# A change to a kernel

A Trainium2 kernel in Tile. Each change is traced through the code before it is run; then its result is given, and at the end why.

## The inputs

From the reference program:

~~~python
D_MODEL = 2048
BATCH = 1
SEQ = 256
DEPTH = 1
MEM_LEN = 256
NORM_EPS = 1e-6
DA_HEADS = 8
DA_QK_DIM = 64
DA_V_DIM = 2 * DA_QK_DIM
DA_WIDTH = DA_HEADS * DA_V_DIM
Q_BLOCK = 128
HG_HEADS = 8
HG_DK = 128
HG_DV = 128
HG_WIDTH = HG_HEADS * HG_DV
HG_CHUNK = 64
MIX_WIDTH = DA_WIDTH + HG_WIDTH
DA_Q_COLS = DA_HEADS * 2 * DA_QK_DIM
DA_K_COLS = DA_HEADS * 2 * DA_QK_DIM
DA_V_COLS = DA_WIDTH
HG_KEY_COLS = HG_HEADS * HG_DK
HG_VAL_COLS = HG_HEADS * HG_DV
IN_SIZES = (DA_Q_COLS, DA_K_COLS, DA_V_COLS, HG_KEY_COLS, HG_KEY_COLS, HG_VAL_COLS, HG_VAL_COLS)
IN_COLS = sum(IN_SIZES)
IN_SPLITS = tuple(int(v) for v in np.cumsum(IN_SIZES)[:-1])
REL_BUCKETS = 32
REL_MAX_DIST = 128
CX_HEADS = 4
CX_HEAD_DIM = 128
CX_WIDTH = CX_HEADS * CX_HEAD_DIM
FFN_HIDDEN = ((8 * D_MODEL // 3 + 255) // 256) * 256
HEAD_DIM = 128
ATTN_WIDTH = D_MODEL // 2
ATTN_HEADS = ATTN_WIDTH // HEAD_DIM
POOL_WIDTH = D_MODEL // 2
POOL_WINDOWS = (2, 4, 8, 16)
SUB_BLOCK = 128
LN_EPS = 1e-5
def setup_inputs(seed=0):
    out = dict(first_inputs(seed))
    for name, value in second_inputs(seed + 1).items():
        if name != "x":
            out[name + "_2"] = value
    return out
def setup_inputs(seed=0):
    import zlib
    import numpy as np
    out = dict(_drawn_inputs(seed))
    spreads = {}
    factors = {'mix_post_g': 3.527,
     'cross_pre_g': 4.438,
     'cross_post_g': 4.392,
     'mem_norm_g': 2.893,
     'ffn_pre_g': 3.736,
     'ffn_post_g': 14.5,
     'da_subln_g': 4.234,
     'hg_onorm_g': 5.991,
     'pool_scale_2': 3.954,
     'ln_mix_b_2': 2.693,
     'ln_ff_b_2': 2.769}
    for name, (base, spread) in spreads.items():
        noise = np.random.default_rng([zlib.crc32(name.encode()), seed]).standard_normal(out[name].shape)
        drawn = base * np.exp(spread * noise) if base else spread * noise
        out[name] = __import__('jax').numpy.asarray(drawn.astype(out[name].dtype))
    for name, factor in factors.items():
        out[name] = (out[name] * factor).astype(out[name].dtype)
    return out
~~~

## The kernel

This version passes the check below. Parts that the changes do not touch are left out, as marked.

~~~python
import math
from contextlib import ExitStack
import numpy as np
import concourse.bacc as bacc
import concourse.bass as bass
import concourse.tile as tile
from concourse import bass_utils, mybir
F32 = mybir.dt.float32
F32R = mybir.dt.float32r
BF16 = mybir.dt.bfloat16
I32 = mybir.dt.int32
U8 = mybir.dt.uint8
AF = mybir.ActivationFunctionType
OP = mybir.AluOpType
AX = mybir.AxisListType
PSUM = bass.MemoryType.PSUM
DRAM = bass.MemoryType.DRAM
D = 2048
S = 256
FFN = 5632
FF = 8192
NEG = -1.0e30
RMS_EPS = 1e-6
LN_EPS = 1e-5
ALPHA = 2.0 ** 0.25
LAM_INIT = 0.8 - 0.6 * math.exp(-0.3 * 0)
HP = 5
LEVELS = (32, 16, 8, 4, 2, 1)
WIDE = 4
ORDER = {2: (0,), 1: (4, 8), 0: (12,)}
ORDER_LN = {1: (0, 4), 0: (8, 12)}
# ... lines 32 to 37 stand in the diff
    t = w.reshape(k // 128, 128, n // 128, 128).transpose(2, 1, 0, 3)
    if k == 1024:
        t = t.reshape(n // 256, 2, 128, 8, 128).transpose(0, 2, 1, 3, 4)
    return t.reshape(-1, 128, 2048)
def _rows(w, n0=0, n1=None):
# ... lines 43 to 48 stand in the diff
    w_in2, w1, w2 = a["w_in_2"][0], a["w_ff1_2"][0], a["w_ff2_2"][0]
    col = lambda w, i, n=1024: w[:, i:i + n]
    f = _cols(col(w_in, 3072))
    w = f[:WIDE].reshape(WIDE, 128, 2, 1024).transpose(2, 0, 1, 3).reshape(WIDE, 2, 128, 1024)
    f[:WIDE] = w.transpose(0, 2, 1, 3).reshape(WIDE, 128, 2048)
    u = [
        f, _cols(col(w_in, 4096)), _cols(col(w_in, 0)), _rows(col(w_in, 2048)),
        _cols(col(w_in, 1024)), _rows(col(w_in, 5120)), _rows(col(w_in, 6144)),
        _rows(w_out[:1024]), _rows(w_out[1024:]),
        _cols(w_ckv[:, :512]), _cols(a["w_cq"][0]), _rows(w_ckv[:, 512:]), _rows(a["w_co"][0]),
    ]
    gate_up = np.stack([_rows(w_fi[:, i:i + FFN]).reshape(-1, 4, 128, 2048) for i in (0, FFN)], axis=1)
    starts = np.cumsum((0,) + FFN_PARTS)
    for step in FFN_ORDER:
        p = int(step[1:])
        lo, hi = int(starts[p]), int(starts[p + 1])
        u.append(gate_up[lo // 4:hi // 4].reshape(-1, 128, 2048) if step[0] == "i" else _rows(w_fo[lo * 128:hi * 128]))
    u += [
        _rows(col(w_in2, 2048, 512)), _cols(col(w_in2, 3072)), _cols(col(w_in2, 0)), _cols(col(w_in2, 1024)),
        _rows(col(w_in2, 2560, 512)),
    ]
    wp = a["w_pool_2"][0].reshape(4, 2, 128, 2, 128).transpose(2, 0, 3, 1, 4)
    u.append(wp.reshape(1, 128, 2048))
    u += [
        _rows(col(w_in2, 4096, 4096)), _rows(a["w_branch_pool_2"][0]), _rows(a["w_branch_attn_2"][0]),
        _rows(a["w_out_2"][0]),
    ]
    starts = np.cumsum((0,) + FF_PARTS)
# ... lines 77 to 83 stand in the diff
    n = np.maximum(n, 0)
    nf = np.maximum(n, 1).astype(np.float32)
    large = 16 + (np.log(nf / np.float32(16)) / np.float32(math.log(8.0)) * np.float32(16)).astype(np.int32)
    return np.where(n < 16, n, np.minimum(large, 31))
def _constants():
    c = {}
    c["ident"] = np.eye(128, dtype=np.float32)
    c["flip"] = np.ascontiguousarray(np.eye(128, dtype=np.float32)[::-1])
    dist = 255 - np.arange(384)
    hot = np.zeros((33, 384), np.float32)
    hot[np.where(dist >= 0, _bucket(dist), 32), np.arange(384)] = 1.0
    c["hot"] = hot
    s = np.arange(128)[:, None]
    masks = []
    for m in LEVELS:
        j = np.arange(64)[None, :]
        masks.append((s // (2 * m) == j // m) & (s % (2 * m) < m))
    c["lvmask"] = np.stack(masks, axis=1).astype(np.int32)
    half = np.arange(64, dtype=np.float32) / np.float32(64)
    inv = (np.float32(10000.0) ** (-half)).astype(np.float32)
    c["invf"] = np.concatenate([inv, inv])[:, None].astype(np.float32)
    d = 128 + np.arange(128)[:, None] - np.arange(256)[None, :]
    cnt = ((d >= 0) & (d <= 128)).astype(int) + ((d >= 0) & (d % 4 == 0)) + ((d >= 0) & (d % 16 == 0))
    dil = np.array([NEG, 0.0, math.log(2.0), math.log(3.0)], np.float32)[cnt]
    c["dil"] = np.concatenate([dil[:, 128:], dil], axis=1)
    c["icnt"] = np.stack([1.0 / np.minimum(np.arange(1, S + 1), w) for w in (2, 4, 8, 16)]).astype(np.float32)
    return c
def _host(a):
    a = {k: np.asarray(v) for k, v in a.items()}
    per = lambda v: np.ascontiguousarray(v.reshape(-1, 128).T)
    x, mem = a["x"][0], a["mem"][0]
    kt = lambda t: np.ascontiguousarray(t.T.reshape(16, 128, S).transpose(1, 0, 2))
    ins = {
        "W": _weights(a), "x": x, "xT": kt(x), "mem": mem, "memT": kt(mem),
        "pv": np.concatenate([per(a[k]) for k in (
            "mix_pre_g", "cross_pre_g", "mem_norm_g", "ffn_pre_g", "ln_mix_g_2", "ln_mix_b_2",
            "pool_scale_2", "hg_lb_logits", "da_subln_g", "hg_onorm_g")], axis=1),
        "rows": np.concatenate([a[k] for k in (
            "mix_post_g", "cross_post_g", "ffn_post_g", "ln_mix_g_2", "ln_mix_b_2", "ln_ff_g_2", "ln_ff_b_2")], axis=0),
        "lamv": np.concatenate([a["lambda_q1"], a["lambda_q2"], a["lambda_k1"], a["lambda_k2"]], axis=0),
        "relb": a["rel_bias"], "pos": a["positions_2"],
    }
    ins.update(_constants())
# ... lines 127 to 135 stand in the diff
    def load(self):
        for _ in self.loading():
            pass
    def loading(self):
        j = self.nl
        t = self.wp.tile([128, 1024], F32, tag="w", name=f"w{j}")
        n = 512 if j == 0 else 1024
        for c in range(0, 1024, n):
            self.nc.sync.dma_start(t[:, c:c + n], self.w[j, :, c:c + n])
            if j == 0:
                yield
        self.loaded[j] = t
        self.nl += 1
    def split(self):
        for _ in self.splitting():
            pass
    def splitting(self):
# ... lines 153 to 161 stand in the diff
            h, l = (self.hp.tile([128, 1024], F32R, tag=x, name=f"{x}{j}") for x in ("h", "l"))
        n = 512 if j == 0 else 1024
        for c in range(0, 1024, n):
            s = slice(c, c + n)
            nc.scalar.activation(out=h[:, s], in_=t[:, s], func=AF.Copy)
# ... lines 167 to 172 stand in the diff
        j = self.used
        while self.ns < min(j + ahead + 1, self.total):
            self.split()
        self.used += 1
        return self.done.pop(j)
class Pair:
    def __init__(self, prog, name, nkt):
        self.t = [prog.slot([128, min(4, nkt - i), 2, S], f"{name}{i}", F32R) for i in range(0, nkt, 4)]
    def part(self, i, k, n, t0, t1):
        v = self.t[k // 4][:, k % 4:k % 4 + n, i, t0:t1]
        return v[:, 0] if n == 1 else v
    def H(self, k, n=1, t0=0, t1=S):
        return self.part(0, k, n, t0, t1)
    def L(self, k, n=1, t0=0, t1=S):
        return self.part(1, k, n, t0, t1)
    def both(self, k):
        return self.t[k // 4][:, k % 4].rearrange("p i t -> p (i t)")
class Chain:
    def __init__(self, before, after0, after1, at=None, ahead=0, splits=(), apart=False):
        self.before, self.after, self.at = before, (after0, after1), at or {}
        self.ahead, self.splits, self.apart = ahead, splits, apart
class Prog:
    def __init__(self, ctx, tc, a, out, dbg=None, stop=None):
        self.tc, self.nc, self.a, self.out = tc, tc.nc, a, out
        self.dbg, self.stop = dbg, stop
        pool = lambda name, bufs, **k: ctx.enter_context(tc.tile_pool(name=name, bufs=bufs, **k))
        self.cp = pool("const", 1)
        self.wp = pool("wp", 5)
        self.hp = pool("hp", HP)
        self.s8 = pool("s8", 14)
        self.m4 = pool("m4", 4)
        self.m2 = pool("m2", 4)
# ... lines 205 to 218 stand in the diff
    def slot(self, shape, name="s", dt=F32):
        return self.s8.tile(shape, dt, tag="s8", name=self.nm(name))
    def t4(self, shape, name="a", dt=F32):
        return self.m4.tile(shape, dt, tag="m4", name=self.nm(name))
    def t2(self, shape, name="b", dt=F32):
        return self.m2.tile(shape, dt, tag="m2", name=self.nm(name))
    def t1(self, shape, name="c", dt=F32):
        return self.m1.tile(shape, dt, tag="m1", name=self.nm(name))
    def two(self):
        return self.t4([128, 1024], "h", F32R), self.t4([128, 1024], "l", F32R)
    def pair(self):
        t = self.slot([128, 2, 1024], "hl", F32R)
# ... lines 231 to 240 stand in the diff
            if used and used + e[1] > self.budget:
                continue
            used += e[1]
            e[1] = next(e[0], None)
            if e[1] is None:
                self.bg.remove(e)
    def start(self, g):
        cost = next(g, None)
        if cost is not None:
            self.bg.append([g, cost])
        return g
    def drain(self, *gs, until=None):
        for g in gs:
            while until is None or not until():
                if next(g, None) is None:
                    self.bg = [e for e in self.bg if e[0] is not g]
                    break
    @staticmethod
    def pipe(stages, n, cost=1.0, order=None):
        for t in range(n + len(stages) - 1):
            yield cost
            for si in order or range(len(stages) - 1, -1, -1):
                if 0 <= t - si < n:
                    stages[si](t - si)
    def later(self, f):
        self.late.append(f)
    def finish(self):
        last, self.last = self.last, []
        for f in last:
            f()
    def settle(self):
        late, self.late = self.late, []
        for f in late:
            f()
    def cols(self, xp, nkt, ntiles, evac, ready=None, wide=0, wider=False):
        mm = self.nc.tensor.matmul
        held, ps = [], {}
        def flush():
            while held and (ready is None or ready()):
                j = held.pop(0)
                p = ps.pop(j)
                evac(j, p if wider else p[:, :S])
        halves = [(j, k8) for j in range(ntiles) for k8 in range(0, nkt, 8)]
        halves[:2 * wide] = [(j, k8) for k8 in (0, 8) for j in range(wide)]
        for j, k8 in halves:
            if k8 == 0:
                ps[j] = self.bank() if j == 3 and (wide or held) else self.acc()
            o = ps[j] if wider else ps[j][:, :S]
            pre = self.pre if j == 0 else {}
            h, l = self.stream.half(0 if pre else self.stream.AHEAD)
            h = h.rearrange("p (k c) -> p k c", c=128)
            l = l.rearrange("p (k c) -> p k c", c=128)
            for k in range(8):
                kt = k8 + k
                if kt in pre:
                    pre[kt]()
                if wider:
                    if kt:
                        mm(o[:, :S], l[:, k], xp.H(kt), start=False, stop=False)
                    mm(o, h[:, k], xp.both(kt), start=kt == 0, stop=kt == nkt - 1)
                    if not kt:
                        mm(o[:, :S], l[:, k], xp.H(kt), start=False, stop=False)
                    continue
                mm(o, h[:, k], xp.H(kt), start=kt == 0, stop=False)
                mm(o, h[:, k], xp.L(kt), start=False, stop=False)
                mm(o, l[:, k], xp.H(kt), start=False, stop=kt == nkt - 1)
            self.settle()
            if (k8 == 0 and (nkt == 16 or j % 2 == 0) or self.often) and not pre:
                self.tick()
                flush()
            if k8 + 8 == nkt:
                self.pre = {}
                held.append(j)
# ... lines 314 to 320 stand in the diff
        n = len(halves) - (lead if chain else 0)
        if chain:
            for i in range(HP, lead + chain.ahead):
                stream.other[stream.used + n + i] = self.two if i < HP + 2 else self.pair
            for i in range(lead, lead + chain.ahead):
                stream.slow.add(stream.used + n + i)
        ps = {}
        def run(cb, k2, hl, tb, part=(0, 1)):
            two = chain and (cb, tb) == (ncb - 1, 1)
            if k2 == 0 and part[0] == 0:
                ps[cb, tb] = (self.acc(), self.bank()) if two else (self.acc(),)
            h, l = hl
            n = 512 // len(ps[cb, tb])
            for i, o in enumerate(ps[cb, tb]):
                if i not in part:
                    continue
                o, c = o[:, :n], slice(i * n, i * n + n)
                for k in range(2):
                    kt = k2 + k
                    xh, xl = xp.H(kt, 1, tb * 128, tb * 128 + 128), xp.L(kt, 1, tb * 128, tb * 128 + 128)
                    mm(o, xh, h[:, k, c], start=kt == 0, stop=False)
                    mm(o, xh, l[:, k, c], start=False, stop=False)
                    mm(o, xl, h[:, k, c], start=False, stop=kt == nkt - 1)
        def done(cb, tb):
            p = ps.pop((cb, tb))
            n = 512 // len(p)
            for i, o in enumerate(p):
                evac(cb * 512 + i * n, tb, o[:, :n])
        def view(hl):
            return [t.rearrange("p (k c) -> p k c", c=512) for t in hl]
        first = []
        for tb in range(2 if lag else 0):
            for i in range(lag):
                if tb == 0:
                    first.append(view(stream.half(2)))
                self.pre.pop((tb, i), lambda: None)()
                run(*halves[i], first[i], tb)
                if tb and i % 2:
# ... lines 359 to 364 stand in the diff
            for tb in range(2):
                run(cb, k2, hl, tb)
            self.settle()
            if i % 2 == 0 or self.often:
                self.tick()
            if k2 == nkt - 2:
                for tb in range(2):
                    done(cb, tb)
        if not chain:
            return
        hls = []
        chain.before()
        for tb in range(2):
            for i in range(lead):
                if tb == 0:
                    hls.append(view(stream.half(min(stream.AHEAD, lead - 1 - i + chain.ahead))))
                cb, k2 = halves[n + i]
                if chain.apart and (cb, tb) == (ncb - 1, 1):
                    break
                if tb and lead - 1 - i in chain.at:
                    chain.at[lead - 1 - i]()
                run(cb, k2, hls[i], tb)
                if tb and i in chain.splits:
                    stream.split()
                if k2 == nkt - 2:
                    done(cb, tb)
            if chain.apart and tb:
                for j in range(2):
                    for i in range(lead - nkt // 2, lead):
# ... lines 394 to 399 stand in the diff
    def sum2(self, out, ps):
        nc = self.nc
        t = self.t1([128, S], "sum")
        nc.scalar.activation(out=t, in_=ps[:, S:], func=AF.Copy)
        nc.vector.tensor_tensor(t if out is None else out, ps[:, :S], t, OP.add)
        return t if out is None else out
    def sum2_times(self, out, ps, r):
        t = self.sum2(None, ps)
        self.nc.vector.tensor_tensor(out, t, r, OP.mult)
    def split_later(self, v, h, l):
        self.later(lambda: self.split2(v, h, l))
    def split_scaled(self, v, g, h, l):
        self.nc.scalar.activation(out=h, in_=v, func=AF.Copy, scale=g)
        self.nc.vector.scalar_tensor_tensor(out=l, in0=v, scalar=g, in1=h.bitcast(F32), op0=OP.mult, op1=OP.subtract)
    def rsqrt(self, v, n, scale, eps, y=None):
        nc = self.nc
        y = self.sm(n, "r") if y is None else y
# ... lines 417 to 433 left out
    def square_sum(self, v, acc):
        junk = self.junk
        n = v.free_size() if callable(getattr(v, "free_size", None)) else v.free_size
        self.nc.scalar.activation(out=junk[:, :n], in_=v, func=AF.Square, accum_out=acc)
    def diag(self, r):
        d = self.t1([128, 2, 128], "dg")
        for tb in range(2):
            self.nc.vector.tensor_scalar(out=d[:, tb], in0=self.ident, scalar1=r[:, tb:tb + 1], scalar2=None, op0=OP.mult)
        return d
    def across(self, d, name="rbc"):
        nc = self.nc
        ps = self.bank()
        for tb in range(2):
            nc.tensor.matmul(ps[:, tb * 128:(tb + 1) * 128], self.ones, d[:, tb], start=True, stop=True)
        o = self.rb.tile([128, S], F32, tag="rb", name=self.nm(name))
        nc.vector.tensor_copy(o, ps[:, :S])
        return o
    def row(self, i, name="row"):
        t = self.slot([128, D], name)
# ... lines 453 to 455 left out
    def dump(self, name, t):
        if self.dbg is not None and name in self.dbg:
# ... lines 458 to 473 left out
    def setup(self):
# ... lines 475 to 481 left out
        xraw = [self.slot([128, 8, S], "xraw") for _ in range(2)]
        def x_in(k0, k1):
            nc.sync.dma_start(xraw[k0 // 8][:, k0 % 8:(k1 - 1) % 8 + 1], a["xT"][:, k0:k1])
        x_in(0, 2)
        first = self.stream.loading()
        next(first)
        x_in(2, 4)
        next(first)
        x_in(4, 8)
        next(first, None)
        for _ in range(3):
            self.stream.load()
        x_in(8, 12)
        x_in(12, 16)
        self.stream.load()
        self.warm(11)
        nc.scalar.activation(out=self.sm(1), in_=self.ones[:, :1], func=AF.Copy)
        self.eps = {}
        for e in (RMS_EPS, LN_EPS):
            self.eps[e] = cp.tile([128, 1], F32, name=self.nm("eps"))
# ... lines 502 to 508 left out
        first = self.stream.splitting()
        for kt in range(16):
# ... lines 511 to 533 left out
        ps = self.acc()
# ... lines 535 to 580 left out
        rb = self.st.tile([33, 8], F32, tag="st", name=self.nm("relb"))
# ... lines 582 to 589 left out
        ps = self.bank()
# ... lines 591 to 609 left out
    def mixer(self):
# ... lines 611 to 617 left out
            def f(j, ps):
                nc.vector.tensor_tensor(t[:, j], ps, rb(), OP.mult)
            return f
        def ev_nat(t, func=AF.Copy):
            def f(c, tb, ps):
                nc.scalar.activation(out=t[:, tb, c:c + 512], in_=ps, func=func, scale=self.rx[:, tb:tb + 1])
# ... lines 624 to 639 left out
        def ev_k(j, ps):
            nc.vector.tensor_tensor(k[:, j], ps, rb(), OP.mult)
            if j == 1:
                self.drain(bias)
                self.da = self.start(self.da_gen(q, k, v_t, o_pair))
        self.cols(self.xT, 16, 8, ev_k)
        self.drain(hg, until=lambda: self.levels_done)
# ... lines 647 to 655 left out
        self.drain(self.da)
        mn = [self.slot([128, D], "mn") for _ in range(2)]
        for tb in range(2):
# ... lines 659 to 665 left out
        self.drain(hg)
        self.x = [self.slot([128, D], "x") for _ in range(2)]
        for tb in range(2):
# ... lines 669 to 671 left out
        self.hT = Pair(self, "hT", 16)
# ... lines 673 to 675 left out
        self.drain(memg)
        self.spreading = self.start(self.beside(pieces, self.rxx))
    def ev_post(self, y, g, ss, add=True):
        nc = self.nc
        def f(c0, tb, ps):
            n = ps.shape[1]
            c = slice(c0, c0 + n)
            if add:
                t = self.t2([128, n], "ysum")
                nc.vector.tensor_tensor(t, ps, y[tb][:, c], OP.add)
            else:
                t = ps
            i = c0 // 256
            self.square_sum(t, ss[:, tb, i:i + 1])
            if n == 512:
                nc.vector.memset(ss[:, tb, i + 1:i + 2], 0.0)
            times = lambda: nc.vector.tensor_tensor(y[tb][:, c], t, g[:, c], OP.mult)
            if n == 512:
                times()
            else:
                self.last.append(times)
        return f
    def da_gen(self, q, k, v, o_pair):
# ... lines 699 to 701 left out
        st = {}
# ... lines 703 to 712 left out
        def part(t, qb):
# ... lines 714 to 765 left out
        def s7(h):
# ... lines 767 to 772 left out
    def head_out(self, o_t, ss, p, g, gate=None):
# ... lines 774 to 787 left out
        def ev(qb):
# ... lines 789 to 792 left out
    def hg_gen(self, fg, qg, rb):
# ... lines 794 to 836 left out
        kt = self.slot([128, 2, 4, S], "kt")
        nc.gpsimd.memset(kt, 0.0)
        at = self.slot([128, 8, S], "attnT")
        nc.gpsimd.memset(at, 0.0)
        items = [(gr, lv) for gr in range(2) for lv in (64,) + LEVELS + ("x",)]
        st, ax, dg, ob = {}, {}, {}, {}
        def view(t, gr, m):
            return t[:, 4 * gr:4 * gr + 4].rearrange("p h (n u m) -> p (h n) u m", u=2, m=m)
        def s0(i):
# ... lines 846 to 868 left out
            ev = e.rearrange("p (u n m) -> p u n m", u=2, m=lv)
# ... lines 870 to 876 left out
        def s1(i):
# ... lines 878 to 893 left out
            ev = e.rearrange("p (u n m) -> p u n m", u=2, m=lv)
# ... lines 895 to 971 left out
    def mem_gen(self, mn):
# ... lines 973 to 980 left out
        for c in range(2):
            raw = self.slot([128, 8, S], "memraw")
            nc.gpsimd.dma_start(raw, self.a["memT"][:, 8 * c:8 * c + 8])
            yield 0.0
            for k in range(8):
                kt = 8 * c + k
# ... lines 987 to 996 left out
    def ln_of(self, tb):
        nc = self.nc
        mv, nm = self.sm(2), self.sm(1)
# ... lines 1000 to 1012 left out
    def layer(self, g, b):
# ... lines 1014 to 1019 left out
        def up(tb, k, n):
            c = slice(k * 128, (k + n) * 128)
            t = x[tb][:, c]
            rs, mean, set_nm, nm = r[tb]
# ... lines 1024 to 1032 left out
    def spread(self, update, xp, g=None):
# ... lines 1034 to 1041 left out
        def ev(tb, k, n):
# ... lines 1043 to 1056 left out
    def chain(self, pieces, order, ahead=3, late=False, stats=None, lagged=False):
        prep, up, tr, ev = pieces
# ... lines 1059 to 1063 left out
            def f():
                for i in ks:
                    tr(0, i, 4)
                for i in ks:
                    if i < 12 or not late:
                        ev(0, i, 4)
            return f
        g = []
        def step(j):
            def f():
                if 0 < j < 7:
                    tr(1, 2 * j + 2, 2)
                ev(1, 2 * j, 2)
                if j < 6:
                    up(1, 2 * j + 4, 2)
                if j == 7:
                    if g:
                        next(g[0])
                    for _ in range(4 - ahead):
                        self.stream.split()
# ... lines 1084 to 1098 left out
        def piece(k, more=None):
            def f():
                tr(1, k, 4)
                ev(1, k, 4)
                if more is not None:
                    up(1, more, 4)
                if more == 12 and stats is not None:
                    self.stats = self.start(self.norm_gen(self.x, stats))
# ... lines 1107 to 1126 left out
    def beside(self, pieces, stats):
        _, up, tr, ev = pieces
# ... lines 1129 to 1159 left out
    def cross(self):
        nc = self.nc
        hT = self.hT
# ... lines 1163 to 1166 left out
        self.drain(self.spreading, until=lambda: self.spread_done)
# ... lines 1168 to 1170 left out
        at = [None]
        held = [self.slot([128, 8, S], "pTc"), False]
# ... lines 1173 to 1186 left out
        held[1] = True
        self.drain(at[0])
# ... lines 1189 to 1192 left out
        self.hT = Pair(self, "hT", 16)
        self.rowsmm(o_pair, 4, 4, self.ev_post(y, g, ss, add=False), self.chain(self.spread(self.residual(y, ss), self.hT, self.ffn_pre), ORDER, late=True, stats=self.rxx, lagged=True))
    def attn(self, q, k, v, nh, scale, mask, p, held=None):
        nc = self.nc
        st = {}
# ... lines 1198 to 1200 left out
        parts = [(qb, n, offs[qb], slice(offs[qb], offs[qb] + n * 128)) for qb, n in blocks]
# ... lines 1202 to 1249 left out
    def ffn(self):
        nc = self.nc
        hT = self.hT
        self.dump("x2", self.x[1])
        y = [self.slot([128, D], "yf") for _ in range(2)]
        hid = {}
        g = self.row(2)
        ss = self.cp.tile([128, 2, 8], F32, tag="ss", name="ss2")
        last = len(FFN_PARTS) - 1
        for step in FFN_ORDER:
            p = int(step[1:])
            nt = FFN_PARTS[p]
# ... lines 1262 to 1269 left out
            def ev(c, tb, ps, p=p):
# ... lines 1271 to 1276 left out
    def ev_glu(self, hp):
        nc = self.nc
        sg = {}
        def f(c0, tb, ps):
            r = self.rxx[:, tb:tb + 1]
            blk, up = divmod(c0 // 512, 2)
            if not up:
                self.drain(self.stats)
                sg[tb] = self.t2([128, 512], "sg")
                nc.scalar.activation(out=sg[tb], in_=ps, func=AF.Silu, scale=r)
                return
            t = sg.pop(tb)
            nc.vector.scalar_tensor_tensor(out=t, in0=ps, scalar=r, in1=t, op0=OP.mult, op1=OP.mult)
            self.turn_later(t, hp, 4 * blk, tb)
        return f
    def turn_later(self, t, hp, k, tb):
        def tr():
            ps = self.bank()
            for i in range(4):
                self.nc.tensor.transpose(ps[:, i * 128:(i + 1) * 128], t[:, i * 128:(i + 1) * 128], self.ident)
            self.later(lambda: self.split2(
                ps.rearrange("p (k t) -> p k t", k=4), hp.H(k, 4, tb * 128, tb * 128 + 128), hp.L(k, 4, tb * 128, tb * 128 + 128)))
        def wait():
            self.later(tr)
        self.later(wait if tb else tr)
# ... lines 1302 to 1347 left out
    def pool_gen(self, u, pp, ic):
        nc = self.nc
        for g in range(4):
# ... lines 1351 to 1361 left out
            nc.vector.tensor_tensor(src, src, ug, OP.subtract)
            self.split2(src, pp.H(2 * g, 2), pp.L(2 * g, 2))
    def mixer2(self):
        nc, a = self.nc, self.a
        cst = self.t4([128, 2 * S + 384], "cs")
# ... lines 1367 to 1374 left out
            def f(j, ps):
                self.sum2(t[:, j], ps)
            return f
        v = self.slot([128, 2, 1024], "v2")
        def ev_v(c0):
            def f(c, tb, ps):
                nc.scalar.activation(out=v[:, tb, c0:c0 + 512], in_=ps, func=AF.Copy)
            return f
        self.rowsmm(xT, 16, 1, ev_v(0), lag=4)
        u = self.slot([128, 8, S], "u")
        self.cols(xT, 16, 8, ev_to(u), wider=True)
        self.dump("u2", u)
        self.drain(rp)
        ic = self.t4([128, 4, S], "ic")
# ... lines 1389 to 1392 left out
        q, k = self.slot([128, 8, S], "q2"), self.slot([128, 8, S], "k2")
# ... lines 1394 to 1398 left out
        self.rowsmm(xT, 16, 1, ev_v(512))
        self.often = False
        self.drain(rq, rk, pg)
        self.dump("q2", q)
        op = Pair(self, "oat", 8)
        at = self.start(self.attn(q, k, v, 8, 128 ** -0.5, dil, op))
        po = Pair(self, "pout", 8)
        mm = nc.tensor.matmul
        for g in range(4):
            if g % 2 == 0:
                wh, wl = (t.rearrange("p (g j k c) -> p g j k c", g=2, j=2, k=2) for t in self.stream.half())
            ps = self.acc() if g % 2 else self.bank()
            for j in range(2):
                o = ps[:, j * S:(j + 1) * S]
                for kk in range(2):
                    kt = 2 * g + kk
                    mm(o, wh[:, g % 2, j, kk], pp.H(kt), start=kk == 0, stop=False)
                    mm(o, wh[:, g % 2, j, kk], pp.L(kt), start=False, stop=False)
                    mm(o, wl[:, g % 2, j, kk], pp.H(kt), start=False, stop=kk == 1)
            for j in range(2):
                nt = 2 * g + j
                nc.scalar.activation(out=po.H(nt), in_=ps[:, j * S:(j + 1) * S], func=AF.Copy, scale=self.pool_scale[:, nt:nt + 1])
            for j in range(2):
                nt = 2 * g + j
                nc.vector.scalar_tensor_tensor(
                    out=po.L(nt), in0=ps[:, j * S:(j + 1) * S], scalar=self.pool_scale[:, nt:nt + 1], in1=po.H(nt).bitcast(F32),
                    op0=OP.mult, op1=OP.subtract)
        self.tick()
        ga, gp = {}, {}
        def ev_gate(ts, name):
            def f(c, tb, ps):
                i = c // 1024
                if i not in ts:
                    ts[i] = self.slot([128, 2, 1024], name)
                nc.scalar.activation(out=ts[i][:, tb, c % 1024:c % 1024 + 512], in_=ps, func=AF.Sigmoid)
# ... lines 1434 to 1436 left out
        self.rowsmm(xT, 16, 4, ev_gate(ga, "ga"))
        self.drain(at)
        self.rowsmm(xT, 16, 4, ev_gate(gp, "gp"))
# ... lines 1440 to 1442 left out
        self.rowsmm(po, 8, 4, ev_yp)
        mg = Pair(self, "mg", 16)
        def ev_ya(c, tb, ps):
            t = of(ga, c, tb)
            nc.vector.tensor_tensor(t, ps, t, OP.mult)
            nc.vector.tensor_tensor(t, t, of(gp, c, tb), OP.add)
            self.turn_later(t, mg, c // 128, tb)
        self.rowsmm(op, 8, 4, ev_ya)
        self.bn = self.cp.tile([128, 2, 8, 6], F32, tag="bn", name="bn0")
        def ev_mix(c, tb, ps):
            t = self.x[tb][:, c:c + ps.shape[1]]
            nc.vector.scalar_tensor_tensor(out=t, in0=t, scalar=ALPHA, in1=ps, op0=OP.mult, op1=OP.add)
            self.moments(c, tb, ps.shape[1])
        self.hT = Pair(self, "hT2", 16)
        self.rowsmm(mg, 16, 4, ev_mix, self.chain(self.spread(self.layer(self.row(3), self.row(4)), self.hT), ORDER_LN, ahead=2, lagged=True))
# ... lines 1458 to 1464 stand in the diff
            p = int(step[1:])
            nt = FF_PARTS[p]
            if step[0] == "i":
                hid[p] = Pair(self, "hid2", nt)
                def ev(c, tb, ps, hp=hid[p]):
                    t = self.t2([128, 512], "sq")
                    nc.scalar.activation(out=t, in_=ps, func=AF.Relu)
                    def square():
# ... lines 1473 to 1479 stand in the diff
                if p == 0:
                    nc.vector.scalar_tensor_tensor(out=t, in0=t, scalar=ALPHA, in1=ps, op0=OP.mult, op1=OP.add)
                else:
                    nc.vector.tensor_tensor(t, ps, t, OP.add)
                if p == last:
                    self.moments(c, tb, ps.shape[1])
            if p < last:
                self.rowsmm(hid.pop(p), nt, 4, ev)
        g, b = self.row(5), self.row(6)
        def out(tb):
            r, mean, set_nm, nm = self.ln_of(tb)
            set_nm()
            cut = lambda i: slice(i * 512, (i + 1) * 512)
            def add(i, eng):
                t = x[tb][:, cut(i)]
                eng.tensor_tensor(t, t, b[:, cut(i)], OP.add)
                (nc.scalar if tb and eng is nc.gpsimd else nc.sync).dma_start(self.out[tb * 128:(tb + 1) * 128, cut(i)], t)
            def norm(i, eng):
                t = x[tb][:, cut(i)]
                if eng is nc.vector:
                    eng.tensor_scalar(out=t, in0=t, scalar1=r, scalar2=nm, op0=OP.mult, op1=OP.add)
                else:
                    eng.activation(out=t, in_=t, func=AF.Identity, scale=r, bias=nm)
            def times(i, eng):
                t = x[tb][:, cut(i)]
                eng.tensor_tensor(t, t, g[:, cut(i)], OP.mult)
            if tb == 0:
                for i in range(4):
                    norm(i, nc.scalar)
                    times(i, nc.vector)
                    add(i, nc.gpsimd)
                return
            ps = [self.acc() if i % 2 else self.bank() for i in range(4)]
            def part(eng, i, v, w, op, to=None):
                eng.tensor_tensor(x[tb][:, cut(i)] if to is None else to, v, w[:, cut(i)], op)
            nc.vector.tensor_scalar(out=ps[0], in0=x[tb][:, cut(0)], scalar1=r, scalar2=nm, op0=OP.mult, op1=OP.add)
            for i in (1, 2, 3):
                nc.scalar.activation(out=ps[i], in_=x[tb][:, cut(i)], func=AF.Identity, scale=r, bias=nm)
            part(nc.vector, 0, ps[0], g, OP.mult)
            add(0, nc.gpsimd)
            part(nc.vector, 1, ps[1], g, OP.mult)
            add(1, nc.gpsimd)
            part(nc.vector, 2, ps[2], g, OP.mult, ps[2])
            part(nc.vector, 3, ps[3], g, OP.mult, ps[3])
            for i in (2, 3):
                part(nc.vector, i, ps[i], b, OP.add)
                nc.sync.dma_start(self.out[tb * 128:(tb + 1) * 128, cut(i)], x[tb][:, cut(i)])
        self.rowsmm(hid.pop(last), FF_PARTS[last], 4, ev, Chain(self.root, lambda: out(0), lambda: out(1), apart=True))
# ... lines 1528 to 1532 left out
def kernel(**arrays):
    ins = _host(arrays)
    nc = bacc.Bacc("TRN2", target_bir_lowering=False, num_devices=1)
    a = {k: nc.dram_tensor(k, v.shape, mybir.dt.from_np(v.dtype), kind="ExternalInput").ap() for k, v in ins.items()}
# ... lines 1537 to 1540 left out
    return np.asarray(res.results[0]["out"]).reshape(1, S, D)
~~~

## The check

Each version is built for the chip and then run in the instruction-level simulator with its race detector on. The run must end, and the outputs must be finite and agree with the reference within bounds. A version can fail by a data race, a semaphore race, a deadlock, NaN or inf, wrong values, a read of memory that it has not written, or a refusal by the build. The simulator fills memory that was never written with NaN and refuses most reads of bytes that still belong to an earlier tile. Tile gives a tile its slot at its first write; tiles of one tag take their slots in the order in which the code first writes them, while other ready work may be reordered; a deadlock over slots is found when the kernel is built.

## Change 1, to the kernel above

~~~diff
--- before.py
+++ after.py
@@ -32,6 +32,7 @@
 FFN_PARTS = (8, 8, 8, 8, 4, 8)
 FFN_ORDER = ("i0", "i1", "o0", "i2", "o1", "i3", "o2", "i4", "o3", "i5", "o4", "o5")
 FF_PARTS = (8,) * 8
+SEQ = "NSNNSNNN"
 FF_ORDER = ("i0", "i1", "o0", "i2", "o1", "i3", "o2", "i4", "o3", "i5", "o4", "i6", "o5", "i7", "o6", "o7")
 def _cols(w):
     k, n = w.shape
@@ -43,6 +44,18 @@
     k, n = w.shape
     t = w.reshape(k // 512, 4, 128, n // 512, 512).transpose(3, 0, 2, 1, 4)
     return t.reshape(-1, 128, 2048)
+def _seven(w):
+    u = []
+    for p, s in enumerate(SEQ):
+        t = w[256 * p:256 * p + 256].reshape(2, 128, 2, 512)
+        if s == "N":
+            u.append(t.transpose(1, 2, 0, 3).reshape(128, 2048))
+        else:
+            u.append(np.stack([t[0, :, 1], t[0, :, 0], t[1, :, 0], t[1, :, 1]], axis=1).reshape(128, 2048))
+    return np.stack(u)
+def _fours():
+    parts = [16 * i for i, s in enumerate(FF_ORDER) if s[0] == "i" and s != "i0"]
+    return [i + 2 * p - 16 * len(FF_ORDER) for i in parts for p, s in enumerate(SEQ) if s == "S"]
 def _weights(a):
     w_in, w_out = a["w_in"][0], a["w_out"][0]
     w_ckv, w_fi, w_fo = a["w_ckv"][0], a["w_ffn_in"][0], a["w_ffn_out"][0]
@@ -77,7 +90,10 @@
     for step in FF_ORDER:
         p = int(step[1:])
         lo, hi = int(starts[p]), int(starts[p + 1])
-        u.append(_rows(w1[:, lo * 128:hi * 128]) if step[0] == "i" else _rows(w2[lo * 128:hi * 128]))
+        if step[0] == "o":
+            u.append(_rows(w2[lo * 128:hi * 128]))
+        else:
+            u.append((_seven if p else _rows)(w1[:, lo * 128:hi * 128]))
     w = np.concatenate(u, axis=0)
     return w.reshape(-1, 128, 2, 1024).transpose(0, 2, 1, 3).reshape(-1, 128, 1024)
 def _bucket(n):
@@ -127,9 +143,16 @@
     return {k: np.ascontiguousarray(v) for k, v in ins.items()}
 class Stream:
     AHEAD = 4
-    def __init__(self, nc, w, wp, hp):
-        self.nc, self.w, self.wp, self.hp = nc, w, wp, hp
-        self.total = w.shape[0]
+    def __init__(self, nc, w, wp, hp, t4, fours):
+        self.nc, self.w, self.wp, self.hp, self.t4 = nc, w, wp, hp, t4
+        self.halves = w.shape[0]
+        self.units, j = [], 0
+        fours = {self.halves + i for i in fours}
+        while j < self.halves:
+            self.units += [(j, i) for i in range(4)] if j in fours else [(j, None)]
+            j += 2 if j in fours else 1
+        self.total = len(self.units)
+        self.four = None
         self.loaded, self.done, self.used = {}, {}, 0
         self.other, self.slow = {}, set()
         self.nl = self.ns = 0
@@ -153,9 +176,13 @@
         nc, j = self.nc, self.ns
         if j >= self.total:
             return
-        while self.nl < min(j + 5, self.total):
+        raw, part = self.units[j]
+        while self.nl < min(raw + 5, self.halves):
             self.load()
-        t = self.loaded.pop(j)
+        if part is not None:
+            self.splitting4(j, raw, part)
+            return
+        t = self.loaded.pop(raw)
         if j in self.other:
             h, l = self.other[j]()
         else:
@@ -167,6 +194,28 @@
             (nc.gpsimd if j in self.slow else nc.vector).tensor_tensor(l[:, s], t[:, s], h[:, s].bitcast(F32), OP.subtract)
             if j == 0:
                 yield
+        self.done[j] = (h, l)
+        self.ns += 1
+    def splitting4(self, j, raw, part):
+        nc = self.nc
+        h, l = (self.hp.tile([128, 1024], F32R, tag=x, name=f"{x}{j}") for x in ("h", "l"))
+        if part == 0:
+            a, b = self.loaded.pop(raw), self.loaded.pop(raw + 1)
+            s, t = self.t4([128, 1024], "s"), self.t4([128, 1024], "t")
+            self.four = a, b, s, t
+        a, b, s, t = self.four
+        lo, hi = slice(0, 512), slice(512, 1024)
+        v, n = (b, s, t, a[:, hi])[part], 512 if part == 3 else 1024
+        nc.scalar.activation(out=h[:, :n], in_=v, func=AF.Copy)
+        if part == 0:
+            nc.vector.tensor_tensor(s[:, lo], a[:, hi], a[:, lo], OP.subtract)
+            nc.vector.tensor_tensor(s[:, hi], b[:, hi], a[:, lo], OP.subtract)
+        if part == 1:
+            nc.vector.tensor_tensor(t[:, lo], b[:, hi], s[:, lo], OP.add)
+            nc.vector.tensor_tensor(t[:, hi], b[:, lo], t[:, lo], OP.subtract)
+        nc.vector.tensor_tensor(l[:, :n], v, h[:, :n].bitcast(F32), OP.subtract)
+        if part == 3:
+            self.four = None
         self.done[j] = (h, l)
         self.ns += 1
     def half(self, ahead=AHEAD):
@@ -205,14 +254,14 @@
         self.m1 = pool("m1", 5)
         self.st = pool("st", 12)
         self.rb = pool("rb", 2)
-        self.pa = pool("pa", 3, space=PSUM)
-        self.pb = pool("pb", 5, space=PSUM)
+        self.ps = pool("ps", 1, space=PSUM)
+        self.turn, self.held = {"pa": 0, "pb": 0}, set()
         self.dp = pool("dr", 1, space=DRAM)
         self.n = 0
         self.bg, self.late, self.last, self.pre = [], [], [], {}
         self.budget, self.often = 3.0, False
         self.q_ready = self.levels_done = False
-        self.stream = Stream(self.nc, a["W"], self.wp, self.hp)
+        self.stream = Stream(self.nc, a["W"], self.wp, self.hp, self.t4, _fours())
     def nm(self, s):
         self.n += 1
         return f"{s}_{self.n}"
@@ -231,10 +280,19 @@
         return t[:, 0], t[:, 1]
     def sm(self, n, name="d", dt=F32):
         return self.st.tile([128, n], dt, tag="st", name=self.nm(name))
+    def at_bank(self, i, name):
+        return self.ps.tile([128, 512], F32, tag=f"b{i}", name=self.nm(name))
+    def next_bank(self, name, ids):
+        while True:
+            i = ids[self.turn[name] % len(ids)]
+            self.turn[name] += 1
+            if i not in self.held:
+                return self.at_bank(i, name)
+            assert not self.held.issuperset(ids)
     def acc(self):
-        return self.pa.tile([128, 512], F32, tag="pa", name=self.nm("pa"))
+        return self.next_bank("pa", (0, 1, 2))
     def bank(self):
-        return self.pb.tile([128, 512], F32, tag="pb", name=self.nm("pb"))
+        return self.next_bank("pb", (3, 4, 5, 6, 7))
     def tick(self):
         used = 0.0
         for e in list(self.bg):
@@ -314,7 +372,7 @@
                 flush()
         self.settle()
         assert not held
-    def rowsmm(self, xp, nkt, ncb, evac, chain=None, lead=7, lag=0):
+    def rowsmm(self, xp, nkt, ncb, evac, chain=None, lead=7, lag=0, begin=None):
         mm = self.nc.tensor.matmul
         stream = self.stream
         halves = [(cb, k2) for cb in range(ncb) for k2 in range(0, nkt, 2)]
@@ -359,6 +417,8 @@
                     stream.split()
                     self.tick()
         assert not self.pre or not lag
+        if begin is not None:
+            begin()
         for i in range(lag, n):
             cb, k2 = halves[i]
             hl = view(stream.half(min(stream.AHEAD, len(halves) - 1 - i) if chain else stream.AHEAD))
@@ -394,6 +454,88 @@
                         run(*halves[n + i], hls[i], tb, (j,))
                     evac((ncb - 1) * 512 + j * 256, tb, ps[ncb - 1, tb][j][:, :256])
             chain.after[tb]()
+    def seven_gen(self, xp, box):
+        nc = self.nc
+        ps = [p for p, s in enumerate(SEQ) if s == "S"]
+        t = self.slot([128, len(ps), 2, 4, 128], "seven", F32R)
+        for i, p in enumerate(ps):
+            yield 1.9
+            w = self.t4([128, 2, 4, 128], "s7")
+            a = w[:, 0].rearrange("p (k x) t -> p k (x t)", k=2)
+            s = w[:, 1]
+            nc.vector.tensor_tensor(a, xp.H(2 * p, 2).bitcast(F32), xp.L(2 * p, 2).bitcast(F32), OP.add)
+            a11, a21, a12, a22 = a[:, 0, :128], a[:, 0, 128:], a[:, 1, :128], a[:, 1, 128:]
+            nc.vector.scalar_tensor_tensor(out=s[:, 0], in0=a21, scalar=-1.0, in1=a22, op0=OP.mult, op1=OP.subtract)
+            nc.vector.scalar_tensor_tensor(out=s[:, 1], in0=s[:, 0], scalar=-1.0, in1=a11, op0=OP.mult, op1=OP.subtract)
+            nc.vector.tensor_tensor(s[:, 2], a11, a21, OP.subtract)
+            nc.vector.tensor_tensor(s[:, 3], a12, s[:, 1], OP.subtract)
+            yield 0.7
+            self.split2(s, t[:, i, 0], t[:, i, 1])
+        box.append(t)
+    def seven(self, xp, st, out, ids, more):
+        nc, mm, stream = self.nc, self.nc.tensor.matmul, self.stream
+        last = len(SEQ) - 1
+        last_s = SEQ.rindex("S")
+        self.held |= set(ids)
+        c = {(tb, nb): self.at_bank(ids[2 * tb + nb], "pc") for tb in range(2) for nb in range(2)}
+        begun, m = set(), {}
+        def prod(o, a, w, end=False):
+            (ah, al), (wh, wl) = a, w
+            first = id(o) not in begun
+            begun.add(id(o))
+            mm(o, ah, wh, start=first, stop=False)
+            mm(o, ah, wl, start=False, stop=False)
+            mm(o, al, wh, start=False, stop=end)
+        def tok(kt, tb):
+            return tuple(f(kt, 1, tb * 128, tb * 128 + 128) for f in (xp.H, xp.L))
+        si = 0
+        for p, s in enumerate(SEQ):
+            if s == "N":
+                for nb in range(2):
+                    h, l = (v.rearrange("p (k c) -> p k c", c=512) for v in stream.half())
+                    for tb in range(2):
+                        for k in range(2):
+                            prod(c[tb, nb], tok(2 * p + k, tb), (h[:, k], l[:, k]), p == last and k == 1)
+                    self.settle()
+                self.tick()
+                continue
+            if si == 0:
+                while self.late:
+                    self.settle()
+                self.held |= set(more)
+                m = {i: self.at_bank(b, "pm") for i, b in zip((5, 7, 6, 1), more)}
+            sum_ = lambda i: (st[:, si, 0, i], st[:, si, 1, i])
+            cut = lambda i: slice(512 * i, 512 * i + 512)
+            k0, end = 2 * p, p == last_s
+            for pair in (((c[0, 0], tok(k0 + 1, 0)), (c[0, 1], sum_(3))), ((m[5], sum_(0)), (m[7], sum_(2))),
+                         ((m[6], sum_(1)), (c[1, 0], tok(k0 + 1, 1))), ((m[1], tok(k0, 0)),)):
+                h, l = stream.half()
+                for i, (o, a) in enumerate(pair):
+                    prod(o, a, (h[:, cut(i)], l[:, cut(i)]), end and any(o is b for b in m.values()))
+                self.settle()
+            self.tick()
+            si += 1
+            if not end:
+                continue
+            u = {i: self.t2([128, 512], f"u{i}") for i in (1, 2, 4, 5)}
+            def shared1():
+                nc.scalar.activation(out=u[1], in_=m[1], func=AF.Copy)
+                nc.vector.tensor_tensor(u[2], m[6], u[1], OP.add)
+                nc.vector.tensor_tensor(u[4], m[5], u[2], OP.add)
+                self.later(shared2)
+            def shared2():
+                nc.vector.tensor_tensor(u[2], m[7], u[2], OP.add)
+                nc.vector.tensor_tensor(u[5], m[5], u[2], OP.add)
+            self.later(shared1)
+        assert not self.late
+        self.held -= set(more)
+        for (tb, nb), t in (((0, 0), u[1]), ((0, 1), u[4]), ((1, 0), u[2]), ((1, 1), u[5])):
+            nc.vector.tensor_tensor(t, c[tb, nb], t, OP.add)
+        self.held -= set(ids)
+        for i, ((tb, nb), t) in enumerate((((0, 0), u[1]), ((0, 1), u[4]), ((1, 0), u[2]), ((1, 1), u[5]))):
+            out(i, tb, nb, t)
+    def wait_later(self, n, f):
+        self.later(f if n == 0 else lambda: self.wait_later(n - 1, f))
     def split2(self, v, h, l):
         self.nc.scalar.activation(out=h, in_=v, func=AF.Copy)
         self.nc.vector.tensor_tensor(l, v, h.bitcast(F32), OP.subtract)
@@ -1458,7 +1600,7 @@
     def ff2(self):
         nc, x = self.nc, self.x
         hT = self.hT
-        hid = {}
+        hid, sg, st = {}, [], []
         self.bn = self.cp.tile([128, 2, 8, 6], F32, tag="bn", name="bn1")
         last = len(FF_PARTS) - 1
         for step in FF_ORDER:
@@ -1473,7 +1615,17 @@
                         nc.vector.tensor_tensor(t, t, t, OP.mult)
                         self.turn_later(t, hp, c // 128, tb)
                     self.later(square)
-                self.rowsmm(hT, 16, nt // 4, ev, lag=4 if p == 0 else 0)
+                if p == 0:
+                    self.rowsmm(hT, 16, nt // 4, ev, lag=4, begin=lambda: sg.append(self.start(self.seven_gen(hT, st))))
+                    continue
+                self.drain(sg[0])
+                def relu2(i, tb, nb, t, hp=hid[p]):
+                    def f():
+                        nc.scalar.activation(out=t, in_=t, func=AF.Relu)
+                        nc.scalar.activation(out=t, in_=t, func=AF.Square)
+                        self.turn_later(t, hp, 4 * nb, 0)
+                    self.wait_later(i, f)
+                self.seven(hT, st[0], relu2, (3, 4, 5, 6), (0, 1, 2, 7))
                 continue
             def ev(c, tb, ps, p=p):
                 t = x[tb][:, c:c + ps.shape[1]]
~~~

### Trace

1. The hunks, in order.
   - `SEQ = "NSNNSNNN"`: a new constant.
   - `_seven`, `_fours`, `_weights`: reorder `w1` for i1 to i7 and list which raw halves form groups of four.
   - `Stream.__init__`: units `(raw, part)`, `halves`, and `total` now counting units.
   - `splitting`, `splitting4`: tags h and l (5 slots), `wp` (5), `m4` (4).
   - PSUM: pools `pa` and `pb` become tags b0 to b7, one buffer each, taken in rotation, with a `held` set.
   - `rowsmm`: a `begin` callback after the lag part.
   - `seven_gen`, `seven`, `wait_later`: one s8 slot, m4 and m2 tiles, eight banks.
   - `ff2`: i0 keeps `rowsmm`; i1 to i7 use `seven` with `relu2`.

2. Weight counts. One i step is 1024 columns by 2048 rows. `_seven` gives 8 units of [128,2048], so 16 halves, and an o step gives 8 units, also 16. `_fours` uses `16 * i + 2 * p - 16 * len(FF_ORDER)`, and FF comes last in `u`, so the negative offsets land on the right halves. S at p=1 replaces raw halves 2 and 3 by four units, and `seven` draws four halves for an S and two for an N. The counts agree.

3. Do raw loads keep up in `splitting4`? At part 0 `nl` reaches raw+5, so raw and raw+1 are both loaded before `self.loaded.pop(raw), self.loaded.pop(raw + 1)`. Parts 1 to 3 keep the same raw and load nothing more. The next unit is raw+2, whose loads go up to raw+6 and reuse the slots of raw and raw+1, both last read by part 3 or earlier in the code. Five slots suffice.

4. Contents of the four units. An S stacks B12, B11, B21, B22, so a = (B12, B11) and b = (B21, B22). Part 0 gives b. s = (B11-B12, B22-B12). t[lo] = B22+B11-B12, and t[hi] = B21 minus that. Part 3 writes only 512 columns of h and l, and its pair has one entry, reading `cut(0)`. Nothing unwritten is read there.

5. Token sums. `a` is [128, 2, 256] with k first, so a11 is kt 2p of block 0 and a21 the same kt of block 1. s0 = -(a21+a22), s1 = a21+a22-a11, s2 = a11-a21, s3 = a12-s1. Products: c00 gets a12·B21; c01 gets s3·B22; m5 = s0·(B11-B12); m7 = s2·(B22-B12); m6 = s1·t[lo]; c10 gets a22·t[hi]; m1 = a11·B11. These are the seven Winograd products with consistent signs. Then u1 = m1, u4 = m1+m6+m5, u2 = m1+m6+m7 and u5 = u2+m5, added to c00, c01, c10 and c11. The algebra is right.

6. Accumulation flags. `begun` marks each bank by `id(o)`, and the tiles stay alive in `c` and `m`, so ids do not repeat. c starts at p=0 and stops at p=7, k=1; m starts at p=1 and stops at p=4. Each group has its own bank, so the Trainium skill's PSUM rule that a first matmul clears `has_written` over the whole bank harms no neighbour. Each vector add takes one PSUM input.

7. Can `next_bank` run out? In i1, ids 3 to 6 are held, so `bank()` yields 7 only. Two squares are left from i0. At p=0, nb0 runs the squares and nb1 runs the block 0 transpose into bank 7. At si==0, `while self.late: self.settle()` finishes the rest before 0, 1, 2 and 7 are held. From there to release the printed lines queue only `shared1` and `shared2`, which take no bank and run in the two settles of p=5, so `assert not self.late` holds. What background generators might remain is not printed.

8. Fixed rotation against a free pool: could a long-held tile stall a tag? In `rowsmm` with a chain, the second accumulator holds one pb bank while transposes rotate through the others. A transpose landing on it would wait for the evacuation. The bodies of `hg_gen`, `attn` and `chain` that hold banks are left out, so nothing further is decided here.

9. Slots. s8 in ff2 from i1 on: x 2, hT 4, st 1, two hid pairs 4, rows 2, so at most 13 of 14. m2: four u tiles fill four slots and are freed by their transposes in the following o step. m4: s and t per S, two S per step. `seven_gen` first reads hT in a tick after `run` has read kt 8 and 9 of both blocks, and `self.drain(sg[0])` completes st before i1.

10. Hand-over in `relu2`. `out(i, tb, nb, t)` is called for i=0..3 with (tb,nb) = (0,0), (0,1), (1,0), (1,1). Inside, `f` runs Relu, Square, then `self.turn_later(t, hp, 4 * nb, 0)`. Does the last argument only choose a delay? `turn_later(self, t, hp, k, tb)` does use it in `self.later(wait if tb else tr)`, but also in `hp.H(k, 4, tb * 128, tb * 128 + 128)` and the matching `hp.L`. It is therefore the destination token block.

11. Run it for hid[1]. i=0 writes kt 0 to 3, tokens 0 to 127. i=1 writes kt 4 to 7, tokens 0 to 127. i=2 has tb=1, k=0 and writes kt 0 to 3, tokens 0 to 127 again, over block 0. i=3 does the same for kt 4 to 7. Columns 128 to 255 of H and L in both tiles of hid[1] get no write. Does anything else write them? hid[1] is `Pair(self, "hid2", nt)`, a fresh pair from s8, and `relu2` with `hp=hid[p]` is its only writer for p > 0.

12. The reader. o1 calls `rowsmm` on hid[1], and `for tb in range(2): run(cb, k2, hl, tb)` takes `xp.H(kt, 1, tb * 128, tb * 128 + 128)`. At tb=1 and kt=0 that is columns 128 to 255. The s8 slots have served many earlier tiles, so those bytes still belong to an earlier tile, and the simulator refuses the read. The same holds for o2 to o7. The i0 path passes the real `tb` through `square`, so o0 is unaffected.

13. Weighing. The algebra, stream units, flags and slots close. The fault at steps 10 to 12 is certain on every schedule: block 1 of the hidden activations for parts 1 to 7 is never stored, and o1 reads it. The wrong values of block 0 would appear only at the output, later than that read. The bank rotation is a lesser, undecided risk of deadlock. The forecast is a refused read of unwritten bytes in the first matmul of o1 on token block 1.

Verdict before the run: it reads memory that it has not written, or goes out of bounds (chance of passing: 3 in 100).

### Result

The version deadlocked.

~~~text
DeadlockException: Deadlock detected!
Tile pa_389_5740 (needed by I-5741, InstMatmult from kernel.py::399) is waiting for a slot of tag 'b2' of pool 'ps' (bufs=1); all of that tag's slots are held by pa_379_5658.
Tile w184_5931 (needed by I-5932, InstDMACopy from kernel.py::167) is waiting for a slot of tag 'w' of pool 'wp' (bufs=5); all of that tag's slots are held by w179_5694, w180_5709, w181_5721, w182_5735, w183_5919.
If the tiles on a line above must be live at the same time, raise bufs= for their tag or give some of them another tag.
  line 1690, in kernel: with tile.TileContext(nc) as tc:
~~~

## Trying a fix

`pa_389` waits in `rowsmm` for tag b2, held by `pa_379`. The `w182` name dates it: splitting half 178 loads it, asked for by half 174. The `w_co` product owns halves 168 to 175, so `pa_379` is `ps[0, 1]`, opened at 168 before the lead part, and `pa_389` is `ps[3, 0]`. The tb=0 pass also takes `ps[1, 0]` and `ps[2, 0]`; `ps[0, 1]` is completed only in the tb=1 pass. `ids[self.turn[name] % len(ids)]` names b2 again on the third acc, though b0 frees. The w line follows behind it. A repair needs any-free-slot allocation, as in pa and pb; `seven` needs exactly their 3 and 5 buffers, so its held set can go. The token-block slip of steps 10 to 12 lies behind this and is mended too.

~~~diff
--- before.py
+++ after.py
@@ -255,6 +255,6 @@
         self.st = pool("st", 12)
         self.rb = pool("rb", 2)
-        self.ps = pool("ps", 1, space=PSUM)
-        self.turn, self.held = {"pa": 0, "pb": 0}, set()
+        self.pa = pool("pa", 3, space=PSUM)
+        self.pb = pool("pb", 5, space=PSUM)
         self.dp = pool("dr", 1, space=DRAM)
         self.n = 0
@@ -281,17 +281,8 @@
     def sm(self, n, name="d", dt=F32):
         return self.st.tile([128, n], dt, tag="st", name=self.nm(name))
-    def at_bank(self, i, name):
-        return self.ps.tile([128, 512], F32, tag=f"b{i}", name=self.nm(name))
-    def next_bank(self, name, ids):
-        while True:
-            i = ids[self.turn[name] % len(ids)]
-            self.turn[name] += 1
-            if i not in self.held:
-                return self.at_bank(i, name)
-            assert not self.held.issuperset(ids)
     def acc(self):
-        return self.next_bank("pa", (0, 1, 2))
+        return self.pa.tile([128, 512], F32, tag="pa", name=self.nm("pa"))
     def bank(self):
-        return self.next_bank("pb", (3, 4, 5, 6, 7))
+        return self.pb.tile([128, 512], F32, tag="pb", name=self.nm("pb"))
     def tick(self):
         used = 0.0
@@ -473,10 +464,9 @@
             self.split2(s, t[:, i, 0], t[:, i, 1])
         box.append(t)
-    def seven(self, xp, st, out, ids, more):
+    def seven(self, xp, st, out):
         nc, mm, stream = self.nc, self.nc.tensor.matmul, self.stream
         last = len(SEQ) - 1
         last_s = SEQ.rindex("S")
-        self.held |= set(ids)
-        c = {(tb, nb): self.at_bank(ids[2 * tb + nb], "pc") for tb in range(2) for nb in range(2)}
+        c = {(tb, nb): self.bank() for tb in range(2) for nb in range(2)}
         begun, m = set(), {}
         def prod(o, a, w, end=False):
@@ -503,6 +493,5 @@
                 while self.late:
                     self.settle()
-                self.held |= set(more)
-                m = {i: self.at_bank(b, "pm") for i, b in zip((5, 7, 6, 1), more)}
+                m = {5: self.acc(), 7: self.acc(), 6: self.acc(), 1: self.bank()}
             sum_ = lambda i: (st[:, si, 0, i], st[:, si, 1, i])
             cut = lambda i: slice(512 * i, 512 * i + 512)
@@ -529,8 +518,6 @@
             self.later(shared1)
         assert not self.late
-        self.held -= set(more)
         for (tb, nb), t in (((0, 0), u[1]), ((0, 1), u[4]), ((1, 0), u[2]), ((1, 1), u[5])):
             nc.vector.tensor_tensor(t, c[tb, nb], t, OP.add)
-        self.held -= set(ids)
         for i, ((tb, nb), t) in enumerate((((0, 0), u[1]), ((0, 1), u[4]), ((1, 0), u[2]), ((1, 1), u[5]))):
             out(i, tb, nb, t)
@@ -1624,7 +1611,7 @@
                         nc.scalar.activation(out=t, in_=t, func=AF.Relu)
                         nc.scalar.activation(out=t, in_=t, func=AF.Square)
-                        self.turn_later(t, hp, 4 * nb, 0)
+                        self.turn_later(t, hp, 4 * nb, tb)
                     self.wait_later(i, f)
-                self.seven(hT, st[0], relu2, (3, 4, 5, 6), (0, 1, 2, 7))
+                self.seven(hT, st[0], relu2)
                 continue
             def ev(c, tb, ps, p=p):
~~~

With free-slot tags, `ps[3, 0]` takes a freed pa slot while `ps[0, 1]` stays open, as before change 1. In `seven`, c takes four of five pb buffers, m takes three pa and the last pb after the pending transposes are settled. Passing `tb` fills both token blocks and delays the last split to about the eighth settle, inside the sixteen of the next o step. The remaining risk is a slot or numerical fault in ff2, never reached so far. Chance of passing: 77 in 100.

The patched version passed the check.

The patched version passes: the build no longer deadlocks and the values agree; it was not run on a chip. It cures the fault and keeps the seven products, giving up fixed bank numbers and `assert not self.held.issuperset(ids)`. The `tb` hunk was not tested alone. "A repair needs any-free-slot allocation" is too strict: putting the bank of the open `ps[0, 1]` into `held` until it is evacuated would make the rotation pass over b2 to b0, but that was not tried. Dating by `w182` rests on `ahead` reaching `Chain` in left-out lines, and "The w line follows behind it" is likely only. No other printed place needs mending.

## Why change 1 failed

The deciding rules are one slot per tag, from `pool("ps", 1, space=PSUM)`, first writes of one tag in code order, as the check states, and the written order that `with tc.manual_schedule():` keeps on every engine. Under that written order an accumulator opened in the rotation therefore needs the matmuls of the previous one on its tag to come earlier in the code. Before the change, the three slots of tag "pa" protected these lines: a new accumulator took whichever slot was free.

The second fault has its own rule: the last argument of `turn_later` chooses the token columns written through `hp.H` and `hp.L`, besides the delay.

On a chip. The build stops while the instructions are being ordered, so no program exists and nothing reaches a chip.

The trace in hindsight. Step 8 went wrong. It asked the right question, "could a long-held tile stall a tag?", but followed only the pb bank of the split last block and then declined to decide. It did not check whether accumulators in `rowsmm` close in the order they open. The printed `n = len(halves) - (lead if chain else 0)` and `for tb in range(2)` around `for i in range(lead)` show that they do not; listing the `acc()` calls of `self.rowsmm(o_pair, 4, 4, ...)` gives the collision at the fifth.

The unprinted bodies were not needed. Step 13's ranking was therefore false: a build deadlock is met before any read.

Steps 10 to 12 name a second slip that stands in the printed code, but no run shows its effect. The patched version has `self.turn_later(t, hp, 4 * nb, tb)`.

To carry over. When a pool of several interchangeable slots becomes single-slot tags taken in fixed rotation, list the allocations of every existing caller in code order, and check that each tile's last use precedes the next first write on its tag, especially where a loop leaves one accumulator open across a later pass.
